# A change to a kernel

A Trainium2 kernel in raw Bass. Each change is traced through the code before it is run; then its result is given, and at the end why.

## The inputs

From the reference program:

~~~python
D_MODEL = 1024
BATCH = 1
SEQ = 256
DEPTH = 2
DEC_BATCH = 8
DEC_SEQ = 4
PAST_LEN = 2048
PAGE_SIZE = 128
MIX_WIDTH = D_MODEL
CONV_WIDTH = MIX_WIDTH // 2
CONV_K = 3
DN_HEADS = 4
DN_HEAD_DIM = (MIX_WIDTH - CONV_WIDTH) // DN_HEADS
DN_WIDTH = DN_HEADS * DN_HEAD_DIM
DN_CONV_K = 4
DN_CHUNK = 64
D_FF = 2816
N_EXPERTS = 8
TOP_K = 2
D_EXPERT = D_FF // 2
N_DENSE = (DEPTH + 1) // 2
N_MOE = DEPTH // 2
DEEPNORM_ALPHA = (2.0 * DEPTH) ** 0.25
DEEPNORM_BETA = (8.0 * DEPTH) ** -0.25
LN_EPS = 1e-5
RMS_EPS = 1e-6
OFF_CB = 0
OFF_CC = OFF_CB + CONV_WIDTH
OFF_CH = OFF_CC + CONV_WIDTH
OFF_QKV = OFF_CH + CONV_WIDTH
OFF_Z = OFF_QKV + 3 * DN_WIDTH
OFF_BETA = OFF_Z + DN_WIDTH
OFF_A = OFF_BETA + DN_HEADS
P_TOTAL = OFF_A + DN_HEADS
kernel_name = 'hymba_conv_gdn_deepnorm_adaln_step'
F32 = jnp.float32
_drawn_inputs = setup_inputs
def setup_inputs(seed: int = 0) -> dict:
    key = jax.random.key(seed)
    ks = jax.random.split(key, 32)
    nrm = jax.random.normal
    d = D_MODEL
    dt = jnp.exp(jax.random.uniform(ks[10], (DEPTH, DN_HEADS), F32, np.log(1e-3), np.log(1e-1)))
    return {
        'x_prompt': nrm(ks[0], (BATCH, SEQ, d), F32),
        'x_sample': nrm(ks[1], (DEC_BATCH, DEC_SEQ, d), F32),
        'state_conv': nrm(ks[2], (DEPTH, DEC_BATCH, CONV_K - 1, CONV_WIDTH), F32),
        'state_dn_conv': nrm(ks[3], (DEPTH, DEC_BATCH, DN_CONV_K - 1, 3 * DN_WIDTH), F32),
        'state_dn': 0.1 * nrm(ks[4], (DEPTH, DEC_BATCH, DN_HEADS, DN_HEAD_DIM, DN_HEAD_DIM), F32),
        'c_prompt': nrm(ks[5], (BATCH, d), F32),
        'c_sample': nrm(ks[6], (DEC_BATCH, d), F32),
        'w_in': nrm(ks[7], (DEPTH, d, P_TOTAL), F32) * d ** -0.5,
        'conv_w': nrm(ks[8], (DEPTH, CONV_K, CONV_WIDTH), F32) * CONV_K ** -0.5,
        'dn_conv_w': nrm(ks[9], (DEPTH, DN_CONV_K, 3 * DN_WIDTH), F32) * DN_CONV_K ** -0.5,
        'a_log': jnp.log(jax.random.uniform(ks[11], (DEPTH, DN_HEADS), F32, 1.0, 16.0)),
        'dt_bias': dt + jnp.log(-jnp.expm1(-dt)),
        'dn_norm_w': 1.0 + 0.02 * nrm(ks[12], (DEPTH, DN_HEAD_DIM), F32),
        'w_out': nrm(ks[13], (DEPTH, MIX_WIDTH, d), F32) * MIX_WIDTH ** -0.5 * DEEPNORM_BETA,
        'w_ada': nrm(ks[14], (DEPTH, d, 6 * d), F32) * d ** -0.5 * 0.2,
        'b_ada': 0.02 * nrm(ks[15], (DEPTH, 6 * d), F32),
        'ln_g': 1.0 + 0.02 * nrm(ks[16], (DEPTH, 2, d), F32),
        'ln_b': 0.02 * nrm(ks[17], (DEPTH, 2, d), F32),
        'w_ff_gate': nrm(ks[18], (N_DENSE, d, D_FF), F32) * d ** -0.5,
        'w_ff_up': nrm(ks[19], (N_DENSE, d, D_FF), F32) * d ** -0.5,
        'w_ff_down': nrm(ks[20], (N_DENSE, D_FF, d), F32) * D_FF ** -0.5 * DEEPNORM_BETA,
        'w_router': nrm(ks[21], (N_MOE, d, N_EXPERTS), F32) * d ** -0.5,
        'b_router': 0.01 * nrm(ks[22], (N_MOE, N_EXPERTS), F32),
        'w_exp_gate': nrm(ks[23], (N_MOE, N_EXPERTS, d, D_EXPERT), F32) * d ** -0.5,
        'w_exp_up': nrm(ks[24], (N_MOE, N_EXPERTS, d, D_EXPERT), F32) * d ** -0.5,
        'w_exp_down': nrm(ks[25], (N_MOE, N_EXPERTS, D_EXPERT, d), F32) * D_EXPERT ** -0.5 * DEEPNORM_BETA,
    }
def setup_inputs(seed=0):
    import zlib
    import numpy as np
    out = dict(_drawn_inputs(seed))
    spreads = {}
    factors = {'dn_norm_w': 7.359, 'b_router': 4.078}
    for name, (base, spread) in spreads.items():
        noise = np.random.default_rng([zlib.crc32(name.encode()), seed]).standard_normal(out[name].shape)
        drawn = base * np.exp(spread * noise) if base else spread * noise
        out[name] = jnp.asarray(drawn.astype(out[name].dtype))
    for name, factor in factors.items():
        out[name] = (out[name] * factor).astype(out[name].dtype)
    return out
~~~

## The kernel

This version passes the check below. Parts that the changes do not touch are left out, as marked.

~~~python
from contextlib import ExitStack
import concourse.bass as bass
from concourse import mybir
F32 = mybir.dt.float32
F32R = mybir.dt.float32r
ALU = mybir.AluOpType
ACT = mybir.ActivationFunctionType
AX_X = mybir.AxisListType.X
P = 128
D = 1024
KT = D // P
NP_ = 256
NSEQ = 8
NT = 4
NS = NSEQ * NT
N = NP_ + NS
DEPTH = 2
CW = 512
CT = CW // P
H = 4
QT = 3 * H
CK, DK = 3, 4
CE = NP_ + CK - 1 + NSEQ * (NT + CK - 1)
DE = NP_ + DK - 1 + NSEQ * (NT + DK - 1)
# ... lines 25 to 36 left out
NU = 9
DEC = 8
C1U = [1, 3, 5, 7, 8]
BLK = 2048
RAW = 6
SPLIT = 2
W_IN = [('k', 8), ('k', 9), ('q', 6), ('q', 7), ('v', 10), ('v', 11),
# ... lines 44 to 52 left out
XRAW = 8
XSPLIT = 4
# ... lines 55 to 59 left out
SLOTS = []
# ... lines 61 to 123 left out
def steps_of():
# ... lines 125 to 129 left out
    def more_ada(n=1):
        for _ in range(n):
            if ada:
                a = ada.pop(0)
                if last:
                    s.append(('adaT', *last.pop()))
                s.append(('ada', *a))
                last.append(a)
# ... lines 138 to 142 left out
    for l in range(DEPTH):
# ... lines 144 to 146 left out
        fill = [(m, t) for m in range(6, 14) for t in range(2)]
        def filler(n=1):
            for _ in range(n):
                tile(l, *fill.pop(0))
# ... lines 151 to 157 left out
        def one(*names):
            for name in names:
                s.append((name, l))
# ... lines 161 to 232 left out
        if l == 0:
            more_ada()
        filler()
        one('tokv')
        if l == 0:
            more_ada()
            filler(2)
        filler()
        one('wt')
        filler()
# ... lines 243 to 248 stand in the diff
        filler()
# ... lines 250 to 269 stand in the diff
        flush()
        if l == 1:
            more_ada()
        s += [('nu', l, 0), ('u', l, 1)]
        flush()
        if l == 0:
            s += [('ffn', l), ('lnm', l, 1)]
            more_ada()
# ... lines 278 to 286 left out
STEPS = steps_of()
# ... lines 288 to 293 left out
    one = lambda *b: {x: 1 for x in b}
# ... lines 295 to 343 left out
def positions():
    n = m = a = 0
    out = []
    for s in STEPS:
        out.append((n, m, a))
# ... lines 349 to 355 stand in the diff
UP_CB = FF // 256
UP_ROUNDS = UP_CB // 3
DOWN_K = [8, 8, 6]
FFN_BLOCKS = 2 * UP_CB + 12
# ... lines 360 to 381 stand in the diff
        _f[_b] += _k
def slot_freed(slot):
    kind, v = LOADS[max(x for x in range(len(LOADS)) if x % RAW == slot)]
    if kind == 'lo':
        return lo_of(v)
    return ("bank_full1", v) if kind == 'tile' else ("ada_used", v + 1)
M_END = FFN_BLOCKS
# ... lines 389 to 393 left out
def program(nc, ins, outs, steps=None):
    steps = STEPS if steps is None else steps
    with ExitStack() as ctx:
# ... lines 397 to 399 left out
        def S(name):
            if name not in sems:
                sems[name] = ctx.enter_context(nc.semaphore(name))
            return sems[name]
        bank = [ctx.enter_context(nc.psum_tensor(f"bank{i}", [P, 512], F32)) for i in range(8)]
        full = [S(f"bank_full{i}") for i in range(8)]
        read = [S(f"bank_read{i}") for i in range(8)]
        raw = sb("raw", [P, RAW, BLK])
        raw_at = nc.sbuf_base - 4 * RAW * BLK
        hi = [sb(f"hi{i}", [P, BLK], F32R) for i in range(SPLIT)]
        hi_at = nc.sbuf_base - 4 * SPLIT * BLK
        lo = [sb(f"lo{i}", [P, BLK], F32R) for i in range(SPLIT)]
# ... lines 412 to 414 left out
        uh_at = nc.sbuf_base - 4 * KT * N
        um_at = nc.sbuf_base
        UL = sb("UL", [P, KT, N], F32R)
        UM = nc.alloc_sbuf_tensor_at("UM", [P, KT, N], F32, offset=um_at)
# ... lines 419 to 439 left out
        small = sb("small", [P, 256])
        adas = sb("adas", [P, 512])
# ... lines 442 to 448 stand in the diff
        def at(name, off, shape, dt=F32):
            n = 1
            for x in shape[1:]:
                n *= x
            assert base + 4 * (off + n) <= limit, (name, base + 4 * (off + n) - limit)
            return nc.alloc_sbuf_tensor_at(name, shape, dt, offset=base + 4 * off)
        U = P * NU
        o = 0
        EXT_O = o; o += 4096
        QKV_O = o; o += QT * N
        CH_O = o; o += CT * CE
        Z_O = o; o += H * N
        T_O = o; o += U
# ... lines 462 to 465 left out
        R_O = o; o += 5 * P
# ... lines 467 to 470 left out
        CB_O = o; o += (4 * DE + 7) // 8 * 8
# ... lines 472 to 476 left out
        M = nc.alloc_sbuf_tensor_at("M", [P, NU, P], F32, offset=uh_at)
        MT = nc.alloc_sbuf_tensor_at("MT", [P, NU, P], F32, offset=uh_at + 4 * U)
        V = at("V", QKV_O + 2 * U, [P, NU, P])
        OT = at("OT", QKV_O, [P, H, N])
        RBO = at("RBO", QKV_O + U, [P, H, N])
        CH = at("CH", CH_O, [P, CT, CE])
        Z = at("Z", Z_O, [P, H, N])
        Tm = at("Tm", T_O, [P, NU, P])
        GS = nc.alloc_sbuf_tensor_at("GS", [P, NU, P], F32, offset=lo_at)
        TTm = at("TTm", TT_O, [P, NU, P])
        GI = nc.alloc_sbuf_tensor_at("GI", [P, NU, P], F32, offset=lo_at + 4 * BLK)
        U32 = at("U32", T_O, [P, KT, N])
        NST = nc.alloc_sbuf_tensor_at("NST", [3 * 9, QT * P], F32, offset=hi_at + 4 * BLK)
        NSC = at("NSC", T_O, [2 * 9, CT * P])
        ATT = at("ATT", ATT_O, [P, NU, P])
        RB = at("RB", ATT_O, [P, H, N])
        SIN = nc.alloc_sbuf_tensor_at("SIN", [3 * NSEQ, QT * P + CW], F32, offset=hi_at + 4 * BLK)
        SQQ = nc.alloc_sbuf_tensor_at("SQQ", [P, H, N], F32, offset=hi_at + 4 * BLK)
# ... lines 495 to 499 left out
        R = at("R", R_O, [P, 5, P])
# ... lines 501 to 504 left out
        CB = at("CB", CB_O, [P, 4, DE])
        WM = nc.alloc_sbuf_tensor_at("WM", [P, H, NSEQ, 36], F32, offset=lo_at)
        QM = nc.alloc_sbuf_tensor_at("QM", [P, H, NSEQ, 36], F32, offset=lo_at + 4 * BLK)
# ... lines 508 to 515 stand in the diff
        PIN = at("PIN", 3 * D, [P, 3, P])
        CIN = at("CIN", 3 * D + 3 * P, [1 + NSEQ, D])
# ... lines 518 to 563 left out
        UG = at_m("UG", o, [P, KT, NSLOT])
# ... lines 565 to 574 left out
        HRX = nc.alloc_sbuf_tensor_at("HRX", [P, XT, WMAX], F32, offset=uh_at)
# ... lines 576 to 611 left out
        def x_lo(dve, g):
# ... lines 613 to 615 left out
            dve.tensor_tensor(lo_x[g % XRAW][:, 0:XG[g][2] * XG[g][3]], x_raw(g),
                              hi_x[g % XSPLIT][:, 0:XG[g][2] * XG[g][3]].bitcast(F32),
                              ALU.subtract).then_inc(S("x_lo_made"), 1)
# ... lines 619 to 624 left out
        def w_src(s):
            l, m = s[1], s[2]
            if s[0] == 'pt':
                c = W_IN[m][1] * 256
                return ins['w_in'][l, :, c:c + 256].rearrange("(k p) n -> p k n", p=P)
            return ins['w_out'][l, :, m * 256:m * 256 + 256].rearrange("(k p) n -> p k n", p=P)
        @block.sync
        def _(sp):
# ... lines 633 to 638 left out
            def load(dst_cols, src, kind):
                n = len(owner)
                if n >= RAW:
                    name, v = freed_by(owner[n - RAW])
                    sp.wait_ge(S(name), v)
                sp.dma_start(dst_cols, src).then_inc(S(f"raw_full{n % RAW}"), 16)
                owner.append(kind)
            def step(s, i, base):
# ... lines 647 to 672 left out
                elif k == 'ada':
                    l, c = s[1], s[2]
                    for half in range(2):
                        src = ins['w_ada'][l, half * 512:half * 512 + 512, c * 512:c * 512 + 512]
                        slot = (n + half) % RAW
# ... lines 678 to 684 stand in the diff
                    sp.dma_start(BR[:, :], ins['b_router']).then_inc(S("router_loaded"), 16)
                elif k == 'ffn':
                    wg, wu, wd = ins['w_ff_gate'][0], ins['w_ff_up'][0], ins['w_ff_down'][0]
                    def up_src(w, j):
                        return w[:, bass.ds(j * 256, 256)].rearrange("(k p) n -> p k n", p=P)
                    def dst(n, kk):
                        return raw[:, n % RAW, 0:kk * 256].rearrange("p (k n) -> p k n", k=kk)
                    for b in range(6):
                        load(dst(n + b, KT), up_src((wg, wu)[b % 2], b // 2), ('lo', m + b))
# ... lines 694 to 747 left out
        def _(pool):
            count = [0]
            def then(ins_):
                count[0] += 1
                ins_.then_inc(S("pool_step"), 1)
                pool.wait_ge(S("pool_step"), count[0])
# ... lines 754 to 808 left out
        def _(pe):
            def fill(base, b, nth=1):
                if base[b] + nth - 1 > 0:
                    pe.wait_ge(read[b], base[b] + nth - 1)
            def mm3(out, wh, wl, xh, xl, start, stop):
                pe.matmul(out, wh, xh, start=start, stop=False)
# ... lines 815 to 821 stand in the diff
                    mm = mm3(bank[b][:, 0:N], wh[:, k, t * P:t * P + P], wl[:, k, t * P:t * P + P],
                             xh[:, k, :], xl[:, k, :], start and k == 0, stop and k == kt - 1)
                return mm
            def x_tiles(b, t, g, xh, xl, start=True, stop=True):
                _, _, kk, w_ = XG[g]
                wh = hi_x[g % XSPLIT][:, 0:kk * w_].rearrange("p (k n) -> p k n", k=kk)
                wl = lo_x[g % XRAW][:, 0:kk * w_].rearrange("p (k n) -> p k n", k=kk)
                for k in range(kk):
                    mm = mm3(bank[b][:, 0:N], wh[:, k, t * P:t * P + P], wl[:, k, t * P:t * P + P],
                             xh[:, k, :], xl[:, k, :], start and k == 0, stop and k == kk - 1)
                return mm
            def slot_tiles(out, g, xh, xl, start, stop):
                _, _, kk, w_ = XG[g]
                wh = hi_x[g % XSPLIT][:, 0:kk * w_].rearrange("p (k n) -> p k n", k=kk)
                wl = lo_x[g % XRAW][:, 0:kk * w_].rearrange("p (k n) -> p k n", k=kk)
# ... lines 837 to 841 left out
            def rest_block(g):
# ... lines 843 to 850 left out
                if b < SUP:
                    ci, up, half = b // 4, b // 2 % 2, b % 2
                    x_, to = UG[:, 4 * half:4 * half + 4, SLOTS[i][1]:SLOTS[i][1] + n_], 2 * up + 1
# ... lines 854 to 861 left out
                else:
                    h, q = DOWN[b - SUP]
                    x_, to = HRX[:, 4 * q:4 * q + kk, P:P + n_], (5 if h else 7)
# ... lines 865 to 880 left out
            def mean_part(d):
                return pe.matmul(bank[6][:, 0:N], ones[:, :], xT[:, d, :], start=(d == 0), stop=(d == KT - 1))
            def sum_rows(src, b):
                return pe.matmul(bank[b][:, 0:N], ones[:, :], src, start=True, stop=True)
            def step(s, i, base):
# ... lines 886 to 910 left out
                elif k == 'ada':
# ... lines 912 to 914 left out
                    for half in range(2):
                        slot = (n + half) % RAW
                        pe.wait_ge(S(f"raw_full{slot}"), 16 * ((n + half) // RAW + 1))
# ... lines 918 to 927 left out
                elif k == 'ba':
# ... lines 929 to 931 left out
                    slot = W_SLOT['pt', l, 0]
                    w_ = raw[:, slot, :].rearrange("p (k n) -> p k n", k=KT)
                    for q in range(QTR):
# ... lines 935 to 940 left out
                        if q == 0:
                            pe.wait_ge(S(f"raw_full{slot}"), 16 * (W_TURN['pt', l, 0] + 1))
# ... lines 943 to 947 left out
                elif k == 'st_in':
# ... lines 949 to 952 left out
                    for j in range(CT):
# ... lines 954 to 956 left out
                elif k == 'ba2':
                    fill(base, 7)
# ... lines 959 to 994 stand in the diff
                    for h, b in enumerate((2, 3, 6, 7)):
# ... lines 996 to 1028 left out
                elif k == 'att' or k == 'kk':
# ... lines 1030 to 1033 left out
                    for q, b in enumerate((6, 7, 2) if k == 'att' else (3, 6, 7)):
                        fill(base, b)
                        for x, u in enumerate([4 * q + y for y in range(4)] if q < 2 else [8]):
# ... lines 1037 to 1039 left out
                            else:
                                cols = slice((u % 2) * P, (u % 2) * P + P)
# ... lines 1042 to 1177 left out
                elif k == 'ffn':
                    for b in range(6):
                        fill(base, b)
                    def up_block(r, b, first):
                        name, v = lo_of(m + b)
                        pe.wait_ge(S(name), r * 6 + v)
                        pair = b % 2
                        c = b // 2
# ... lines 1186 to 1192 stand in the diff
                                pe.wait_ge(S("u_split"), QTR * l + q + 1)
                                for t in range(2):
                                    for k in (2 * q, 2 * q + 1):
                                        mm = mm3(bank[t][:, 0:N], wh[:, k, t * P:t * P + P], wl[:, k, t * P:t * P + P],
                                                 UH[:, k, :], UL[:, k, :], k == 0, k == KT - 1)
                        else:
                            for t in range(2):
                                mm = tiles(None, 2 * pair + t, t, m + b, KT, UH, UL)
# ... lines 1201 to 1477 left out
        def _(act):
# ... lines 1479 to 1482 left out
                stores[name] = stores.get(name, 0) + 16
                act.dma_start(dst, src).then_inc(S(name), 16)
# ... lines 1485 to 1491 stand in the diff
                if g >= XSPLIT:
                    act.wait_ge(S("x_mm"), g - XSPLIT + 1)
                act.activation(hi_x[q][:, 0:XG[g][2] * XG[g][3]], x_raw(g), ACT.Copy).then_inc(S("x_hi_made"), 1)
# ... lines 1495 to 1512 left out
            def step(s, i, base):
# ... lines 1514 to 1531 left out
                elif k == 'u' and s[2] == 1:
                    for q in range(QTR):
                        act.wait_ge(S("u_made"), QTR * (2 * l + 1) + q + 1)
                        act.activation(UH[:, 2 * q:2 * q + 2, :], U32[:, 2 * q:2 * q + 2, :], ACT.Copy).then_inc(S("uh_made"), 1)
                elif k == 'xs':
                    act.wait_ge(S("u_made"), QTR * (2 * l + 1))
                    if l == 0:
                        act.activation(xT[:, :, :], xT[:, :, :], ACT.Copy, scale=ALPHA).then_inc(S("x_scaled"), 1)
                    else:
                        scale_x(XAM)
                elif k == 'ba':
# ... lines 1543 to 1554 stand in the diff
                            mm = act.copy(EXT[:, j, DS0:].rearrange("p (s t) -> p s t", s=NSEQ)[:, :, DK - 1:],
                                          bank[b][:, NP_:N].rearrange("p (s t) -> p s t", s=NSEQ))
                            mm.then_inc(read[b], 1)
                        elif what == 'z':
                            got(base, b)
                            act.activation(Z[:, (blk_ - 12) * 2 + t, :], bank[b][:, 0:N], ACT.Silu).then_inc(read[b], 1)
                        elif what == 'c':
                            got(base, b)
                            act.wait_ge(read[t], base[t])
                            act.copy(CTM[:, t, :], bank[b][:, 0:N]).then_inc(read[b], 1)
# ... lines 1565 to 1625 left out
                elif k == 'wt':
                    got(base, 2)
                    act.activation(WT[:, :, :], bank[2][:, :], ACT.Copy, scale=-1.0).then_inc(read[2], 1)
# ... lines 1629 to 1631 left out
                elif k == 'c0':
                    got(base, 7)
                    act.copy(OT[:, :, 0:P], bank[7][:, :].rearrange("p (h t) -> p h t", h=H)).then_inc(read[7], 1)
                elif k == 'c2':
                    got(base, 7)
                    act.copy(OT[:, :, P:NP_], bank[7][:, :].rearrange("p (h t) -> p h t", h=H)).then_inc(read[7], 1)
                    act.wait_ge(read[7], base[7] + 1)
                    act.wait_ge(S("o_dec"), l + 1)
                    act.activation(SQO[:, :, :], OT[:, :, :], ACT.Square).then_inc(S("o_squared"), 1)
# ... lines 1641 to 1648 left out
                elif k == 'cs_out':
                    got(base, 6)
                    act.copy(NSC[:, :], bank[6][0:18, :]).then_inc(read[6], 1)
# ... lines 1652 to 1654 left out
                elif k == 'lnm':
                    if s[2] == 0:
                        for b in (0, 1):
                            act.wait_ge(full[b], base[b])
                        if l == 0:
                            act.wait_ge(S("nst_stored"), 32)
# ... lines 1661 to 1667 left out
                elif k == 'lnv':
                    rsqrt(LNR, (7,), base, 1.0 / D, 0, "ln_rstd")
                    if s == ('lnv', 0, 0):
                        hi_part(m + 1)
                elif k == 'ffn':
                    def after(r, b):
# ... lines 1674 to 1680 stand in the diff
                                act.wait_ge(S("ffn_up_read"), c)
                            for t in range(2):
                                mm = act.activation(SG[:, t, :], bank[t][:, 0:N], ACT.Silu)
                            mm.then_inc(S("ffn_gate_read"), 1)
                        else:
                            act.wait_ge(S("hf_made"), c + 1)
                            act.activation(HH[:, bass.ds(c * 2, 2), :], HF[:, :, :], ACT.Copy).then_inc(S("hh_made"), 1)
# ... lines 1688 to 1698 left out
                elif k == 'moe':
# ... lines 1700 to 1713 left out
                    act.wait_ge(S("nst_stored"), 32 * DEPTH)
# ... lines 1715 to 1720 left out
                    for g in range(XFIRST[DENSE]):
# ... lines 1722 to 1733 left out
                        elif b < XUP:
                            act.wait_ge(S("xhf_made"), r * XCB + (j + 1))
                            act.activation(XHH[:, 2 * j:2 * j + n_t, :], XHF[:, 0:n_t, :], ACT.Copy).then_inc(S("xhh_made"), 1)
# ... lines 1737 to 1744 left out
                        if r == DENSE - 1 and b == XUP + 1:
                            w_ = SLOTS[TILES[DENSE][0]][2]
                            v = slice(SLOTS[TILES[DENSE][0]][1], SLOTS[TILES[DENSE][0]][1] + w_)
                            act.activation(UGH[:, :, 0:w_], UG[:, :, v], ACT.Copy).then_inc(S("ugh_made"), 1)
                    for g in range(XFIRST[DENSE], NX):
# ... lines 1750 to 1793 left out
                        if b == 13 and r + 1 < NE:
# ... lines 1795 to 1797 left out
                            act.activation(UGH[:, :, 0:w_], UG[:, :, v], ACT.Copy).then_inc(S("ugh_made"), 1)
                        if r == NE - 1 and b in (16, 17):
# ... lines 1800 to 1802 left out
                            act.activation(YSH[0:n_, 0, 512 * h:512 * h + 512], (SGX, HFX)[h][0:n_, 1, :],
                                           ACT.Copy).then_inc(S("ysh_made"), 1)
# ... lines 1805 to 1827 left out
        def _(dve):
            count = [0]
            count_u = [0]
            def then(ins_):
                count[0] += 1
                ins_.then_inc(S("dve_step"), 1)
                dve.wait_ge(S("dve_step"), count[0])
# ... lines 1835 to 1847 left out
            def make_u(U, fac, add, q):
# ... lines 1849 to 1853 left out
                for d_ in (2 * q, 2 * q + 1):
                    dve.tensor_scalar(U[:, d_, 0:NP_], xT[:, d_, 0:NP_], fac[:, d_, 0:1], add[:, d_, 0:1],
                                      ALU.mult, ALU.add)
                dve.wait_ge(S("u_scaled"), count_u[0])
                dve.tensor_tensor(v, v, rep(add[:, d, 1:], 3, NT), ALU.add).then_inc(S("u_made"), 1)
            def u_low(l, q):
# ... lines 1860 to 1871 stand in the diff
                k = s[0]
                l = s[1] if len(s) > 1 else 0
# ... lines 1874 to 1878 left out
                elif k == 'params':
# ... lines 1880 to 1890 left out
                    dve.nop().then_inc(S("par_made"), 1)
# ... lines 1892 to 1907 left out
                elif k == 'st_cp':
# ... lines 1909 to 1913 left out
                    dve.tensor_copy(CH[:, :, CS0:].rearrange("p j (s t) -> p j s t", s=NSEQ)[:, :, :, 0:CK - 1],
                                    bank[6][:, 24 * QT:24 * QT + 64].rearrange("p (j s t) -> p j s t", j=CT, s=NSEQ)).then_inc(read[6], 1)
                elif k == 'ba2':
# ... lines 1917 to 1927 left out
                    dve.nop().then_inc(S("ab_made"), 1)
# ... lines 1929 to 1937 left out
                elif k in ('pt', 'wo'):
                    t = s[3]
                    b = t
                    if k == 'wo':
# ... lines 1942 to 1947 left out
                        if s[2] == 3 and t == 1:
                            dve.wait_ge(read[b], base[b] + 1)
                            dve.nop().then_inc(S("x_added"), 1)
                    else:
                        what, blk_ = W_IN[s[2]]
                        if what == 'h':
# ... lines 1954 to 1962 left out
                            if j == CT - 1:
                                dve.wait_ge(read[b], base[b] + 1)
                                dve.tensor_copy(CSC[:, :, 0:2], CH[:, :, CS0 - 2:CS0])
                                then(dve.tensor_copy(CSC[:, :, 2:18].rearrange("p j (s t) -> p j s t", s=NSEQ),
                                                     CH[:, :, CS0:].rearrange("p j (s t) -> p j s t", s=NSEQ)[:, :, :, NT:]))
                                dve.nop().then_inc(S("cs_taken"), 1)
                        elif what == 'b':
                            j = blk_ * 2 + t
                            wk = lambda q: pT[:, 1, 96 + (l * CK + q) * CT + j:97 + (l * CK + q) * CT + j]
                            W_ = CE - CK + 1
                            y = YTM[:, 0:W_]
                            if j > 0:
                                dve.wait_ge(read[1 - t], base[1 - t])
# ... lines 1976 to 1981 stand in the diff
                            dve.tensor_tensor(CH[:, j, NP_:N].rearrange("p (s t) -> p s t", s=NSEQ),
                                              bank[b][:, NP_:N].rearrange("p (s t) -> p s t", s=NSEQ), ys,
# ... lines 1984 to 2012 left out
                elif k == 'gs':
# ... lines 2014 to 2017 left out
                    dve.nop().then_inc(read[2], 1)
                    dve.nop().then_inc(S("gc_made"), 1)
# ... lines 2020 to 2030 left out
                    for b in (3, 6, 7):
                        dve.nop().then_inc(read[b], 1)
# ... lines 2033 to 2066 left out
                elif k == 'kk':
# ... lines 2068 to 2078 left out
                    dve.nop().then_inc(S("m_made"), 1)
                elif k == 'tm':
# ... lines 2081 to 2084 left out
                    dve.tensor_tensor(TTm[:, :, :], rep(ident[:, :], 1, NU), TTm[:, :, :], ALU.subtract).then_inc(S("t_made"), 1)
# ... lines 2086 to 2093 left out
                elif k == 'Y':
                    b, bt, us = GRP[s[3]]
                    n_ = len(us)
                    for t_, bb in ((Tm, b), (TTm, bt)):
# ... lines 2098 to 2101 left out
                        dve.tensor_tensor(v, v, bank[bb][:, 0:n_ * P].rearrange("p (u t) -> p u t", t=P),
                                          ALU.subtract).then_inc(read[bb], 1)
# ... lines 2104 to 2113 left out
                elif k == 'c1':
# ... lines 2115 to 2118 left out
                    dve.tensor_tensor(V[:, DEC, :], bank[3][:, 0:P], WQ[:, 0, :], ALU.subtract).then_inc(read[3], 1)
# ... lines 2120 to 2122 left out
                elif k == 'c2':
                    got(base, 3)
                    dve.tensor_copy(OT[:, :, NP_:N], bank[3][:, 0:P].rearrange("p (h t) -> p h t", h=H)).then_inc(S("o_dec"), 1)
                    dve.nop().then_inc(read[3], 1)
# ... lines 2127 to 2129 left out
                        op = dve.scalar_tensor_tensor(SP[:, h, :], SP[:, h, :], EG[:, h, P - 1:P],
                                                      bank[2][:, h * P:h * P + P], ALU.mult, ALU.add)
# ... lines 2132 to 2150 stand in the diff
                    for b in (0, 1):
# ... lines 2152 to 2159 stand in the diff
                    dve.wait_ge(read[6], base[6] + 1)
                    for q in range(QTR):
                        v = xT[:, 2 * q:2 * q + 2, :]
                        dve.tensor_tensor(v, v, rep(LNM[:, :], 1, 2), ALU.subtract).then_inc(S("x_centred"), 1)
                    dve.wait_ge(S("x_centred"), QTR * (2 * l + s[2] + 1))
                elif k == 'lnv':
                    if s[2] == 0:
                        if l == 0:
                            low(SPLITS[m][0], m, 0, 0)
# ... lines 2169 to 2203 left out
                elif k == 'ffn':
                    dve.wait_ge(S("sd_stored"), 16)
                    dve.wait_ge(S("sp_stored"), 16)
                    def finish(r, c):
# ... lines 2208 to 2217 left out
                        dve.nop().then_inc(S("hf_made"), 1)
                        low(n, m, r, 2 * c + 3)
                        dve.wait_ge(S("hh_made"), j + 1)
                        dve.tensor_tensor(HL[:, bass.ds(j * 2, 2), :], HF[:, :, :], HH[:, bass.ds(j * 2, 2), :].bitcast(F32),
                                          ALU.subtract).then_inc(S("h_split"), 1)
                    for c in range(2):
                        dve.nop().then_inc(S(f"down_read{c}"), 1)
# ... lines 2225 to 2240 left out
                    dve.nop().then_inc(S("x_added"), 1)
                elif k == 'moe':
# ... lines 2243 to 2255 left out
                    dve.tensor_tensor(PR[:, :, :], lg, rep(top, 2, NE), ALU.subtract).then_inc(S("logits_shifted"), 1)
# ... lines 2257 to 2260 left out
                    dve.nop().then_inc(S("sel_made"), 1)
                    def ut_lo(x):
                        dve.wait_ge(S("uth_made"), x + 1)
                        v = slice(x // NTT * 512, x // NTT * 512 + 512)
                        dve.tensor_tensor(UTL[:, x % NTT, v], bank[x][0:TT, :], UTH[:, x % NTT, v].bitcast(F32),
                                          ALU.subtract).then_inc(S("utl_made"), 1)
# ... lines 2267 to 2320 left out
                    for g in range(XFIRST[DENSE]):
# ... lines 2322 to 2326 left out
                        if b < XUP and b % 2 == 1:
# ... lines 2328 to 2335 left out
                            dve.nop().then_inc(S("xhf_made"), 1)
                            dve.wait_ge(S("xhh_made"), r * XCB + (j + 1))
                            dve.tensor_tensor(XHL[:, 2 * j:2 * j + n_t, :], XHF[:, 0:n_t, :],
                                              XHH[:, 2 * j:2 * j + n_t, :].bitcast(F32), ALU.subtract).then_inc(S("xh_split"), 1)
# ... lines 2340 to 2350 left out
                        if r == DENSE - 1 and b == XUP + 2:
# ... lines 2352 to 2354 left out
                            dve.tensor_tensor(UGL[:, :, 0:w_], UG[:, :, v],
                                              UGH[:, :, 0:w_].bitcast(F32), ALU.subtract).then_inc(S("ugl_made"), 1)
# ... lines 2357 to 2369 left out
                    for g in range(XFIRST[DENSE], NX):
# ... lines 2371 to 2400 left out
                        if b == 14 and r + 1 < NE:
# ... lines 2402 to 2404 left out
                            dve.tensor_tensor(UGL[:, :, 0:w_], UG[:, :, v], UGH[:, :, 0:w_].bitcast(F32),
                                              ALU.subtract).then_inc(S("ugl_made"), 1)
                        if r == NE - 1 and b in (16, 17):
# ... lines 2408 to 2416 left out
                            dve.tensor_tensor(YSL[0:n_, 0, v], yf, YSH[0:n_, 0, v].bitcast(F32),
                                              ALU.subtract).then_inc(S("ysl_made"), 1)
                        elif b in (16, 17):
                            h = b - 16
                            dve.wait_ge(S("ysh_made"), 2 * rs + h + 1)
                            for t, i in enumerate(TILES[r]):
                                n_, c = SLOTS[i][2] * SPREAD[i], 512 // SPREAD[i]
                                v = slice(c * h, c * h + c)
                                dve.scalar_tensor_tensor(YSL[0:n_, t, v], bank[(4 if h else 6) + t][0:n_, 0:c],
                                                         GSL[0:n_, i:i + 1], YSH[0:n_, t, v].bitcast(F32),
                                                         ALU.mult, ALU.subtract).then_inc(S("ysl_made"), 1)
# ... lines 2428 to 2463 left out
~~~

## The check

Each version is built for the chip and then run in the instruction-level simulator with its race detector on. The run must end, and the outputs must be finite and agree with the reference within bounds. A version can fail by a data race, a semaphore race, a deadlock, NaN or inf, wrong values, a read of memory that it has not written, or a refusal by the build. The simulator fills memory that was never written with NaN and refuses most reads of bytes that still belong to an earlier tile.

## Change 1, to the kernel above

~~~diff
--- before.py
+++ after.py
@@ -243,6 +243,7 @@
         one('c0')
         filler()
         one('c1')
+        s.append(('wl', l, 0))
         if l == 0:
             more_ada()
             filler()
@@ -250,20 +251,22 @@
         one('c2')
         if l == 0:
             filler()
-        filler(len(fill) - 1)
+        filler(len(fill) - 2)
+        s.append(('wl', l, 1))
+        filler()
         one('cs_out', 'on')
         filler()
         one('og')
-        s.append(('su', l, 0))
-        for m in range(4):
-            for t in range(2):
-                s.append(('wo', l, m, t))
-            if m == 0:
-                s.append(('su', l, 1))
-            if l == 0 and m in (1, 2):
-                more_ada()
-            if m == 2:
-                one('sd_out')
+        s += [('su', l, 0), ('sm', l, 0)]
+        s += [('wo', l, 0, 0), ('wo', l, 0, 1), ('wl', l, 2)]
+        s += [('wo', l, 1, 0), ('sa', l, 0), ('wo', l, 1, 1), ('wl', l, 3)]
+        if l == 0:
+            more_ada()
+        s += [('su', l, 1), ('sm', l, 1), ('wo', l, 2, 0), ('sa', l, 1), ('wo', l, 2, 1)]
+        if l == 0:
+            more_ada()
+        one('sd_out')
+        s += [('wo', l, 3, 0), ('wo', l, 3, 1)]
         s.append(('lnm', l, 0))
         more_ada()
         s.append(('lnv', l, 0))
@@ -349,7 +352,7 @@
         if s[0] == 'ada':
             n, a = n + 2, a + 2
         elif s[0] in ('pt', 'wo') and s[3] == 0:
-            n = n + 1
+            n, m = n + 1, m + (s[0] == 'wo')
         elif s[0] == 'ffn':
             n, m = n + FFN_BLOCKS, m + FFN_BLOCKS
     return out
@@ -360,22 +363,28 @@
 POS = positions()
 W_SLOT = {_s[:3]: _p[0] % RAW for _s, _p in zip(STEPS, POS) if _s[0] in ('pt', 'wo') and _s[3] == 0}
 W_TURN = {_s[:3]: _p[0] // RAW for _s, _p in zip(STEPS, POS) if _s[0] in ('pt', 'wo') and _s[3] == 0}
+W_SPLIT = {_s[:3]: _p[1] for _s, _p in zip(STEPS, POS) if _s[0] == 'wo' and _s[3] == 0}
 SPLITS = []
 for _s, (_n, _m, _a) in zip(STEPS, POS):
+    if _s[0] == 'wo' and _s[3] == 0:
+        SPLITS.append((_n, BLK))
     if _s[0] == 'ffn':
         SPLITS += [(_n + _b, BLK) for _b in range(2 * UP_CB)]
         SPLITS += [(_n + 2 * UP_CB + _b, DOWN_K[_b % 3] * 256) for _b in range(12)]
 F0 = next(p[1] for t, p in zip(STEPS, POS) if t[0] == 'ffn')
-BY_DVE = [F0 <= x < F0 + FFN_BLOCKS for x in range(len(SPLITS))]
 def lo_of(m):
-    return ("lo_made_dve" if BY_DVE[m] else "lo_made"), BY_DVE[:m + 1].count(BY_DVE[m])
+    return "lo_made", m + 1
+def half_of(m):
+    return (m + 1) % SPLIT
 LOADS = []
 _f = [0] * 8
 for _s, (_n, _m, _a) in zip(STEPS, POS):
     if _s[0] == 'ada':
         LOADS += [('ada', _a), ('ada', _a + 1)]
-    elif _s[0] in ('pt', 'wo') and _s[3] == 0:
+    elif _s[0] == 'pt' and _s[3] == 0:
         LOADS.append(('tile', _f[1] + 1))
+    elif _s[0] == 'wo' and _s[3] == 0:
+        LOADS.append(('lo', _m))
     elif _s[0] == 'ffn':
         LOADS += [('lo', _m + _b) for _b in range(FFN_BLOCKS)]
     for _b, _k in banks_of(_s).items():
@@ -442,7 +451,7 @@
         pb = sb("pb", [P, N + P])
         KV8 = sb("KV8", [P, 2, P])
         CSC = sb("CSC", [P, CT, 2 * (1 + NSEQ)])
-        splits = sum(FFN_BLOCKS for x in steps if x[0] == 'ffn')
+        splits = F0 + FFN_BLOCKS
         base = nc.sbuf_base
         base = (base + 63) // 64 * 64
         limit = nc.sbuf_usable_end
@@ -508,8 +517,10 @@
         X = nc.alloc_sbuf_tensor_at("X", [P, NU, P], F32, offset=hi_at)
         SQO = at("SQO", CB_O, [P, H, N])
         EG = at("EG", EG_O, [P, 5, P])
-        CTM = nc.alloc_sbuf_tensor_at("CTM", [P, 2, N], F32, offset=hi_at + 4 * U)
-        YTM = nc.alloc_sbuf_tensor_at("YTM", [P, CE], F32, offset=hi_at + 4 * (U + 2 * N))
+        CTM = at("CTM", CB_O, [P, 2, N])
+        YTM = at("YTM", R_O, [P, CE])
+        WIH = nc.alloc_sbuf_tensor_at("WIH", [P, KT, N], F32R, offset=uh_at)
+        WIL = at("WIL", T_O, [P, KT, N], F32R)
         XAM = at("XAM", CT_O, [P, 2, KT])
         CST = at("CST", WT_O, [P, QT, 27])
         XIN = at("XIN", 0, [P, 3, D])
@@ -678,7 +689,8 @@
                         load(raw[:, slot, :].rearrange("p (k n) -> p k n", k=4),
                              src.rearrange("(k p) n -> p k n", p=P), ('ada', a + half))
                 elif k in ('pt', 'wo') and s[3] == 0:
-                    load(raw[:, n % RAW, :].rearrange("p (k n) -> p k n", k=KT), w_src(s), ('tile', base[1] + 1))
+                    load(raw[:, n % RAW, :].rearrange("p (k n) -> p k n", k=KT), w_src(s),
+                         ('tile', base[1] + 1) if k == 'pt' else ('lo', m))
                 elif s == ('lnm', 1, 0):
                     sp.wait_ge(S("o_squared"), l + 1)
                     sp.dma_start(WR[:, :, :], ins['w_router'][0].rearrange("(k p) n -> p k n", p=P)).then_inc(S("router_loaded"), 16)
@@ -815,7 +827,7 @@
                 pe.matmul(out, wl, xh, start=False, stop=False)
                 return pe.matmul(out, wh, xl, start=False, stop=stop)
             def tiles(base, b, t, m, kt, xh, xl, start=True, stop=True, nth=1, last=True):
-                s_ = m % SPLIT
+                s_ = half_of(m)
                 wh = hi[s_][:, 0:kt * 256].rearrange("p (k n) -> p k n", k=kt)
                 wl = lo[s_][:, 0:kt * 256].rearrange("p (k n) -> p k n", k=kt)
                 for k in range(kt):
@@ -959,36 +971,42 @@
                     for c in range(3):
                         mm = pe.matmul(bank[7][:, 8 * c:8 * c + 8], pb[:, c * P:c * P + P], sel[:, 0:8], start=True, stop=True)
                     mm.then_inc(full[7], 1)
-                elif k in ('pt', 'wo'):
+                elif k == 'pt':
                     t = s[3]
                     slot = W_SLOT[s[:3]]
                     if t == 0:
                         pe.wait_ge(S(f"raw_full{slot}"), 16 * (W_TURN[s[:3]] + 1))
+                    fill(base, t)
+                    w_ = raw[:, slot, :].rearrange("p (k n) -> p k n", k=KT)
+                    for d in range(KT):
+                        mm = pe.matmul(bank[t][:, 0:N], w_[:, d, t * P:t * P + P], UM[:, d, :], start=(d == 0), stop=(d == KT - 1))
+                    mm.then_inc(full[t], 1)
+                elif k == 'wo':
+                    t = s[3]
+                    x = W_SPLIT[s[:3]]
+                    if t == 0:
+                        pe.wait_ge(S("lo_made"), x + 1)
                         if s[2] == 0:
-                            fill(base, 0)
                             fill(base, 1)
                     fill(base, t)
-                    w_ = raw[:, slot, :].rearrange("p (k n) -> p k n", k=KT)
-                    def part(t, ds):
-                        for d in ds:
-                            if k == 'pt':
-                                x_ = UM[:, d, :]
-                            else:
-                                x_ = CH[:, d, 0:N] if d < CT else OT[:, d - CT, :]
-                            mm = pe.matmul(bank[t][:, 0:N], w_[:, d, t * P:t * P + P], x_, start=(d == 0), stop=(d == KT - 1))
-                        return mm
-                    if k == 'wo' and s[2] == 0:
+                    if s[2] > 0:
+                        tiles(None, t, t, x, KT, WIH, WIL).then_inc(full[t], 1)
+                    elif t == 0:
+                        wh = hi[half_of(x)][:, :].rearrange("p (k n) -> p k n", k=KT)
+                        wl = lo[half_of(x)][:, :].rearrange("p (k n) -> p k n", k=KT)
+                        for ds in [range(CT - 1)] + [(d,) for d in range(CT - 1, KT)]:
+                            pe.wait_ge(S("w_split"), KT * l + ds[-1] + 1)
+                            for y in range(2):
+                                for d in ds:
+                                    mm = mm3(bank[y][:, 0:N], wh[:, d, y * P:y * P + P], wl[:, d, y * P:y * P + P],
+                                             WIH[:, d, :], WIL[:, d, :], d == 0, d == KT - 1)
+                                if d == KT - 1:
+                                    mm.then_inc(full[y], 1)
+                    if s[2] == 3:
                         if t == 0:
-                            part(0, range(CT))
-                            part(1, range(CT))
-                            pe.wait_ge(S("o_gated"), l + 1)
-                        part(t, range(CT, KT)).then_inc(full[t], 1)
-                    else:
-                        part(t, range(KT)).then_inc(full[t], 1)
-                    if k == 'wo' and s[2] > 0:
-                        if s[2] == 1 and t == 0:
                             fill(base, 6)
-                        mean_part(2 * s[2] + t - 2)
+                        for d in (range(4), range(4, 6))[t]:
+                            mean_part(d)
                 elif k == 'ss':
                     pe.wait_ge(S("squared"), 2 * H * l + H * (1 if s[2] == 'k' else 2))
                     sq = SQ if s[2] == 'k' else SQQ
@@ -1186,7 +1204,7 @@
                         if not (first and c == 0):
                             pe.wait_ge(S("ffn_gate_read") if pair == 0 else S("ffn_up_read"), r * 3 + c)
                         if r == 0 and b == 0 and first:
-                            s_ = m % SPLIT
+                            s_ = half_of(m)
                             wh = hi[s_][:, :].rearrange("p (k n) -> p k n", k=KT)
                             wl = lo[s_][:, :].rearrange("p (k n) -> p k n", k=KT)
                             for q in range(QTR):
@@ -1485,7 +1503,7 @@
             def hi_part(m):
                 n, cols = SPLITS[m]
                 act.wait_ge(S(f"raw_full{n % RAW}"), 16 * (n // RAW + 1))
-                act.activation(hi[m % SPLIT][:, 0:cols], raw[:, n % RAW, 0:cols], ACT.Copy).then_inc(S("hi_made"), 1)
+                act.activation(hi[half_of(m)][:, 0:cols], raw[:, n % RAW, 0:cols], ACT.Copy).then_inc(S("hi_made"), 1)
             def x_hi(g):
                 q = g % XSPLIT
                 act.wait_ge(S(f"x_full{g % XRAW}"), 16 * (g // XRAW + 1))
@@ -1543,12 +1561,23 @@
                     got(base, 7)
                     act.copy(pb[:, 0:N - NS], bank[7][:, 0:NP_])
                     act.copy(pb[:, NP_:NP_ + P].rearrange("p (h t) -> p h t", h=H), rep(bank[7][:, NP_:N], 1, H)).then_inc(read[7], 1)
+                elif k == 'wl':
+                    for b in (0, 1):
+                        act.wait_ge(full[b], base[b])
+                    hi_part(W_SPLIT['wo', l, s[2]])
+                elif k == 'og':
+                    for h in range(H):
+                        act.wait_ge(S("o_gated"), H * l + h + 1)
+                        act.activation(WIH[:, CT + h, :], OT[:, h, :], ACT.Copy).then_inc(S("w_hi"), 1)
                 elif k in ('pt', 'wo'):
                     t = s[3]
                     b = t
                     if k == 'pt':
                         what, blk_ = W_IN[s[2]]
-                        if what in 'qkv':
+                        if what == 'b':
+                            act.wait_ge(read[b], base[b] + 1)
+                            act.activation(WIH[:, blk_ * 2 + t, :], CH[:, blk_ * 2 + t, 0:N], ACT.Copy).then_inc(S("w_hi"), 1)
+                        elif what in 'qkv':
                             j = (blk_ - 6) * 2 + t
                             got(base, b)
                             act.copy(EXT[:, j, DK - 1:DK - 1 + NP_], bank[b][:, 0:NP_])
@@ -1674,7 +1703,7 @@
                         act.wait_ge(S("ffn_mm"), r * 6 + (b + 1))
                         hb = m + b + 2
                         act.wait_ge(S(f"raw_full{(n + b + 2) % RAW}"), r * 16 + 16 * ((n + b + 2) // RAW + 1))
-                        act.activation(hi[hb % SPLIT][:, :], raw[:, (n + b + 2) % RAW, :], ACT.Copy).then_inc(S("hi_made"), 1)
+                        act.activation(hi[half_of(hb)][:, :], raw[:, (n + b + 2) % RAW, :], ACT.Copy).then_inc(S("hi_made"), 1)
                         c = r * 3 + b // 2
                         if b % 2 == 0:
                             if b >= 2 or not isinstance(r, int) or r > 0:
@@ -1860,12 +1889,15 @@
                 dve.wait_ge(S("uh_made"), QTR * l + q + 1)
                 v = slice(2 * q, 2 * q + 2)
                 dve.tensor_tensor(UL[:, v, :], U32[:, v, :], UH[:, v, :].bitcast(F32), ALU.subtract).then_inc(S("u_split"), 1)
+            def w_low(l, d, x):
+                dve.wait_ge(S("w_hi"), KT * l + d + 1)
+                dve.tensor_tensor(WIL[:, d, :], x, WIH[:, d, :].bitcast(F32), ALU.subtract).then_inc(S("w_split"), 1)
             def low(n, m, r, b):
-                s_ = (m + b) % SPLIT
+                s_ = half_of(m + b)
                 cols = BLK if b < 2 * UP_CB else DOWN_K[(b - 2 * UP_CB) % 3] * 256
                 dve.wait_ge(S("hi_made"), r * 6 + (m + b + 1))
                 dve.tensor_tensor(lo[s_][:, 0:cols], raw[:, (n + b) % RAW, 0:cols],
-                                  hi[s_][:, 0:cols].bitcast(F32), ALU.subtract).then_inc(S("lo_made_dve"), 1)
+                                  hi[s_][:, 0:cols].bitcast(F32), ALU.subtract).then_inc(S("lo_made"), 1)
             dve.wait_ge(S("ident_made"), 1)
             def step(s, i, base):
                 n, m, a = POS[i]
@@ -1976,6 +2008,8 @@
                             then(dve.tensor_scalar(y, CH[:, j, 0:W_], wk(0), None, ALU.mult))
                             for q in (1, 2):
                                 then(dve.scalar_tensor_tensor(y, CH[:, j, q:q + W_], wk(q), y, ALU.mult, ALU.add))
+                            if j > 0:
+                                w_low(l, j - 1, CH[:, j - 1, 0:N])
                             got(base, b)
                             dve.tensor_tensor(CH[:, j, 0:NP_], bank[b][:, 0:NP_], y[:, 0:NP_], ALU.mult)
                             ys = YTM[:, CS0:].rearrange("p (s t) -> p s t", s=NSEQ)[:, :, 0:NT]
@@ -2132,19 +2166,25 @@
                     op.then_inc(read[2], 1)
                     dve.wait_ge(read[2], base[2] + 1)
                     dve.nop().then_inc(S("s2_made"), 1)
-                elif k == 'su':
+                elif k == 'wl':
+                    x = W_SPLIT['wo', l, s[2]]
+                    low(SPLITS[x][0], x, 0, 0)
+                elif k == 'sm':
                     q = s[2]
                     s4 = slice(4 * q, 4 * q + 4)
                     for h in range(H):
                         dec = EG[:, 4, h * NS:h * NS + NS].rearrange("p (s t) -> p s t", t=NT)[:, s4, NT - 1]
                         op = dve.tensor_tensor(SD[:, s4, h, :], SD[:, s4, h, :], rep(dec, 2, P), ALU.mult)
                     then(op)
+                elif k == 'sa':
+                    q = s[2]
+                    s4 = slice(4 * q, 4 * q + 4)
                     for h, b in enumerate((2, 3, 6, 7)):
-                        dve.wait_ge(full[b], base[b] + 1)
+                        dve.wait_ge(full[b], base[b])
                         v = SD[:, s4, h, :]
                         dve.tensor_tensor(v, v, bank[b][:, :].rearrange("p (s t) -> p s t", t=P), ALU.add).then_inc(read[b], 1)
                     if q == 1:
-                        dve.wait_ge(read[7], base[7] + 1)
+                        dve.wait_ge(read[7], base[7])
                         dve.nop().then_inc(S("sd_made"), 1)
                 elif k == 'og':
                     nw = pT[:, 1, 64 + l:65 + l]
@@ -2152,8 +2192,11 @@
                         dve.wait_ge(read[b], base[b])
                     dve.wait_ge(S("o_norm"), l + 1)
                     then(dve.scalar_tensor_tensor(OT[:, :, :], OT[:, :, :], nw, RBO[:, :, :], ALU.mult, ALU.mult))
-                    then(dve.tensor_tensor(OT[:, :, :], OT[:, :, :], Z[:, :, :], ALU.mult))
-                    dve.nop().then_inc(S("o_gated"), 1)
+                    w_low(l, CT - 1, CH[:, CT - 1, 0:N])
+                    for h in range(H):
+                        dve.tensor_tensor(OT[:, h, :], OT[:, h, :], Z[:, h, :], ALU.mult).then_inc(S("o_gated"), 1)
+                    for h in range(H):
+                        w_low(l, CT + h, OT[:, h, :])
                 elif k == 'lnm':
                     got(base, 6)
                     dve.tensor_scalar(LNM[:, :], bank[6][:, 0:N], 1.0 / D, None, ALU.mult).then_inc(read[6], 1)
~~~

### Trace

1. The diff, in order.
- Steps: adds `wl` 0 to 3 (weight splits for `wo`). `su` becomes `su` on PE plus `sm` and `sa` on DVE.
- `positions`, `W_SPLIT`, `SPLITS`, `LOADS`, `lo_of`, `half_of`: `wo` blocks join the hi/lo numbering; the half becomes `(m + 1) % SPLIT`; one semaphore `lo_made`.
- `splits = F0 + FFN_BLOCKS`.
- Buffers: CTM moves to `CB_O`, YTM to `R_O`; new WIH at `uh_at`, WIL at `T_O`.
- SP: a `wo` load is freed by `lo_made`.
- PE: `tiles` uses `half_of`; `wo` becomes three-term products over hi/lo and WIH/WIL on banks 0 and 1; means on bank 6 move to `wo` 3.
- ACT: `wl`, `og`, and the `b` tiles write hi and WIH, incrementing `hi_made` and `w_hi`.
- DVE: `w_low` writes WIL and increments `w_split`; `wl` runs `low`; `sm`/`sa`; `og` gates per head.

2. Split numbering. Layer 0 `wo` has m = 0..3, so F0 = 4; FFN_BLOCKS = 2*11 + 12 = 34; layer 1 `wo` has 38..41. Halves for 0,1,2,3,4 are 1,0,1,0,1. Could `hi_part(2)` overwrite half 1 while `wo` 0 is being read? `wl` 2 follows both `wo` 0 steps, and ACT first runs `act.wait_ge(full[b], base[b])` for banks 0 and 1, which the last matmul of each bank increments. DVE's `low` waits `hi_made` of that split, so lo is covered through ACT. `wl` 3 after `wo` 1 is the same for half 0. PE waits `lo_made` at x+1, that is 1, 2, 3, 4, and DVE makes the lows in that order. This closes.

3. PE `wo` 0. With t = 0 it fills banks 0 and 1 and runs ds = (0,1,2), then 3, 4, 5, 6, 7, waiting `w_split` for 8l + 3, 4, 5, 6, 7, 8. Four conv parts and four heads give 8 per layer, in order d = 0..7. At d = 7 each bank gets its `full` increment; step t = 1 adds none. Counts agree with one per step. Interleaving two groups is safe, since they stand in different banks.

4. Means. At `wo` 3, t = 0, `mean_part(0..3)` reads xT chunks of `wo` 0 and 1; `fill(base, 0)` waits for the read of `wo` 2, t = 0, later on DVE. At t = 1 chunks 4 and 5 follow `fill(base, 1)`, which covers `wo` 2, t = 1. Chunks 6 and 7 fall to `lnm`, whose PE lines are left out. Bank 6 is filled after `sa` 1. No fault here.

5. `sm`/`sa`. `su` now advances base before `sa`, so `full[b] >= base[b]` equals the old `base[b] + 1`, and `read[7] >= base[7]` matches too. `sm` scales SD before `sa` adds, with `then(op)` between. Closed.

6. `wl` 0 and NST. `hi_part(0)` writes hi[1], where NST, SIN and SQQ lie. The printed `act.wait_ge(S("nst_stored"), 32)` stands in `lnm`, after `wl` 0; `wl` itself waits only for banks 0, 1 and `raw_full`. Is a DMA store of NST possibly still reading? The lines that write and store NST, and any earlier wait, are left out, so this stays open as a possible race. QM at lo[1] is likewise read by left-out lines.

7. CTM and YTM. CTM is 576 floats at `CB_O`, shared with CB and SQO; YTM is 306 floats of R's 640. Where the c and b tiles stand against the last CB and R reads depends on left-out steps. No finding.

8. WIL at `T_O` is [P, 8, 288], floats 0 to 2303. Who else uses these bytes while WIL lives? Tm and TTm are solver buffers. U32 comes after the layer norm. But NSC is `at("NSC", T_O, [2 * 9, CT * P])`: partitions 0 to 17, floats 0 to 511. That covers all 288 columns of WIL[:, 0, :] and columns 0 to 223 of WIL[:, 1, :].

9. When is NSC written? ACT at `cs_out`: `act.copy(NSC[:, :], bank[6][0:18, :])`. The list has 16 fill tiles. `filler(len(fill) - 2)` leaves two, one goes after `wl` 1, then `cs_out`, `on`, and the sixteenth tile. So 15 tiles precede `cs_out`.
DVE writes `w_low(l, j - 1, ...)` in the b tile of j. With four b tiles, j = 1 is at latest tile 14 and j = 2 at latest tile 15. Hence WIL 0 and 1 are emitted before `cs_out` on any tile order that keeps j ascending.

10. Is there an order that saves WIL, or a race first? ACT in the b tile of j = 2 waits `read[b] >= base[b] + 1`, which DVE increments after `w_low(l, 1)` in its own strict FIFO queue (the Trainium skill's PSUM page says the VectorE queue is strict FIFO). `cs_out` stands later on ACT's queue. So the NSC write comes after the WIL writes. PE's `su` fills bank 6 and thus waits for the copy's `read[6]` before `wo`. The accesses are therefore ordered, but in the wrong order.

11. Effect. Nothing rewrites WIL 0 or 1: `og` writes d = 3 to 7 and the b tile of j = 3 writes d = 2. PE then multiplies hi weights by `WIL[:, 0, :]` and `WIL[:, 1, :]`, whose first 18 partitions hold conv-state values of ordinary size in place of small residuals. That adds false input in up to 36 of the 1024 channels of `wo`, and reaches the residual stream of both layers. The values are finite. The NSC store itself reads right data, since d = 2 starts at float 576, past 511.

12. Weighing. The NSC copy over WIL is certain on every schedule and gives finite wrong outputs. The NST store in step 6 is a possible race which rests on left-out lines. The forecast is wrong values, with a data race as the next candidate.

Verdict before the run: it gives wrong values (chance of passing: 4 in 100).

### Result

The version read memory that it had not written, or went out of bounds.

~~~text
RuntimeError: Attempt to read data for sbuf tensor WIL_90 (id: 85) accessed memory that's potentially conflicting with
  - NSC_66 (line 463, 
~~~

## Trying a fix

Steps 8 to 11 found this: the message, cut after `NSC_66 (line 463,`, refuses a read of `WIL_90`. NSC must avoid chunks 0 to 3 and be stored before `og` writes chunks 4 and 5. Step 6's overwrite of NST is likely the same slip.

~~~diff
--- before.py
+++ after.py
@@ -497,5 +497,5 @@
         U32 = at("U32", T_O, [P, KT, N])
         NST = nc.alloc_sbuf_tensor_at("NST", [3 * 9, QT * P], F32, offset=hi_at + 4 * BLK)
-        NSC = at("NSC", T_O, [2 * 9, CT * P])
+        NSC = at("NSC", T_O + U, [2 * 9, CT * P])
         ATT = at("ATT", ATT_O, [P, NU, P])
         RB = at("RB", ATT_O, [P, H, N])
@@ -1565,6 +1565,11 @@
                     for b in (0, 1):
                         act.wait_ge(full[b], base[b])
+                    if s[2] == 0:
+                        for stored_as, stored_to in stores.items():
+                            act.wait_ge(S(stored_as), stored_to)
                     hi_part(W_SPLIT['wo', l, s[2]])
                 elif k == 'og':
+                    for stored_as, stored_to in stores.items():
+                        act.wait_ge(S(stored_as), stored_to)
                     for h in range(H):
                         act.wait_ge(S("o_gated"), H * l + h + 1)
~~~

`U` is 1152, four chunks of 288, so NSC touches only chunks 4 and 5, still inside U32's bytes. ACT waits for its counted stores before `w_hi`, which holds back DVE's lows of those chunks. The waits name only issued DMAs, so no deadlock follows. The risk is that the left-out store lines do not count in `stores`, or that layer 1 hides another overlap. Chance of passing: 64 in 100.

The patched version read memory that it had not written, or went out of bounds.

~~~text
RuntimeError: Attempt to read data for sbuf tensor CTM_87 (id: 82) accessed memory that's potentially conflicting with
  - SQO_85 (line 463, 
~~~

### A second try, on top of the first

The WIL fault no longer shows; another that it hid does. The message, cut after `SQO_85 (line 463,`, refuses a read of `CTM_87`. The change's line `CTM = at("CTM", CB_O, [P, 2, N])` puts CTM's 576 floats inside SQO's 1152. ACT fills CTM at a `c` tile and squares OT into SQO at `c2`; likely an `h` tile of layer 1 reads CTM afterwards, since that layer leaves more tiles until after `c2`. CTM needs bytes outside SQO. Its old ones, floats 1152 to 1727 of `hi[0]`, lie past X and are next taken by `wl` 1, after fourteen tiles. `cs_out` precedes tile sixteen and needs CSC from the last `h` tile, so that tile is among the first fifteen, and likely among the fourteen. ACT must also wait for DVE's reads there.

~~~diff
--- before.py
+++ after.py
@@ -518,5 +518,5 @@
         SQO = at("SQO", CB_O, [P, H, N])
         EG = at("EG", EG_O, [P, 5, P])
-        CTM = at("CTM", CB_O, [P, 2, N])
+        CTM = nc.alloc_sbuf_tensor_at("CTM", [P, 2, N], F32, offset=hi_at + 4 * U)
         YTM = at("YTM", R_O, [P, CE])
         WIH = nc.alloc_sbuf_tensor_at("WIH", [P, KT, N], F32R, offset=uh_at)
@@ -1568,4 +1568,7 @@
                         for stored_as, stored_to in stores.items():
                             act.wait_ge(S(stored_as), stored_to)
+                    if s[2] == 1:
+                        for b in (0, 1):
+                            act.wait_ge(read[b], base[b])
                     hi_part(W_SPLIT['wo', l, s[2]])
                 elif k == 'og':
~~~

CTM no longer shares bytes with SQO. The waits on `read` hold back the split into `hi[0]` until the first fourteen tiles have been read out of banks 0 and 1, and DVE needs nothing that ACT does later, so no cycle forms. It rests on CTM being read only by `h` tiles. The main risk is YTM over R at `R_O`, or a further overlap in layer 1 that this fault hid. Chance of passing: 70 in 100.

The patched version passed the check.

The pass bears out both overlaps and both moves; this is a cure, not run on a chip. The NST wait in `wl` 0 and the `read` waits in `wl` 1 were not tested alone. "ACT must also wait" is stronger than shown: a `b` tile after the last `h` tile on its bank would already give that order through `read[b]`. `stores` and the `h` tiles' reading of CTM were guesses at left-out lines.

## Why change 1 failed

The deciding rule is the check's own: most reads of bytes that still belong to an earlier tile are refused. Sharing an offset is not enough for that: the order of the writes decides whose bytes they are. Here NSC's write is ordered after WIL's and before PE's read, so the order gives no shelter. Before the change no WIL stood at `T_O`, so nothing there had to outlive NSC.

The second fault falls under the same rule. A scratch buffer that lives across `c2` may not share bytes with SQO, which `c2` writes. Before the change CTM began at `hi_at + 4 * U`, just past the end of X, and so kept clear of SQO. The first fault stopped the run in layer 0, before the layer 1 reads of CTM.

By the code, a chip would be harmed too: the matmul would take convolution state as the low parts of its input. Not run.

The trace in hindsight. The cause was reached in steps 8 to 10, and the arithmetic there holds: 15 tiles precede `cs_out`, and 288 + 224 = 512 floats are covered. The wrong step is 11, carried into 12: "The values are finite" was taken as the outcome, though the check's own text refuses most such reads before any output is compared. The refusal was therefore decidable.

Step 7 named CTM, CB and SQO at `CB_O` and made no finding. The second run showed a fault there. Its exact order rests on left-out lines, but the shared offset and the fillers that only layer 0 runs before `c2` are printed, and made it a candidate.

Step 6 named a second risk, `hi_part` writing hi[1] while NST is still being stored. No run reported it. The patched version waits in `wl` 0 for the stores that ACT has counted; whether that was needed is not shown.

To carry over. When a new or moved buffer takes an old offset, list every other name whose bytes overlap its own and, for each layer, see whether a write to that name falls between the buffer's write and its read. If one does, forecast the checker's refusal of the read before wrong values.
